# A change to a kernel

A Trainium2 kernel in Tile. Each change is traced through the code before it is run; then its result is given, and at the end why.

## The inputs

From the reference program:

~~~python
D_MODEL = 1024
BATCH = 1
SEQ = 1024
DEPTH = 2
DEC_BATCH = 8
DEC_SEQ = 8
PAST_LEN = 2048
PAGE_SIZE = 128
N_HEADS = 8
HEAD_DIM = 64
ROT_DIM = HEAD_DIM // 4
ROPE_THETA = 500000.0
CONV_WIDTH = 3
D_FF = -(-8 * D_MODEL // (3 * 256)) * 256
Q_BLOCK = 128
LN_EPS = 1e-5
SUBLN_EPS = 1e-5
ALPHA = (2 * DEPTH) ** 0.25
BETA = (8 * DEPTH) ** -0.25
SCALE = HEAD_DIM ** -0.5
ATTN_LAYER = 1
kernel_name = "hybrid_shortconv_diffattn_decoder_step"
_drawn_inputs = setup_inputs
def setup_inputs(seed: int = 0) -> dict:
    key = jax.random.key(seed)
    ks = jax.random.split(key, 24)
    D, F, f32 = D_MODEL, D_FF, jnp.float32
    n_pages = PAST_LEN // PAGE_SIZE
    n_used = DEC_BATCH * n_pages
    n_pool = n_used + max(1, n_used // 4)
    nrm = lambda k, shp: jax.random.normal(k, shp, f32)
    page_table = jax.random.permutation(ks[5], n_pool)[:n_used].astype(jnp.int32).reshape(DEC_BATCH, n_pages)
    return {
        "x_prompt": nrm(ks[0], (BATCH, SEQ, D)),
        "x_sample": nrm(ks[1], (DEC_BATCH, DEC_SEQ, D)),
        "state_conv": nrm(ks[2], (DEC_BATCH, CONV_WIDTH - 1, D)),
        "cache_k": nrm(ks[3], (n_pool, PAGE_SIZE, 2 * N_HEADS, HEAD_DIM)),
        "cache_v": nrm(ks[4], (n_pool, PAGE_SIZE, N_HEADS, 2 * HEAD_DIM)),
        "page_table": page_table,
        "w_conv_in": nrm(ks[6], (D, 3 * D)) * D ** -0.5,
        "w_conv": nrm(ks[7], (CONV_WIDTH, D)) * CONV_WIDTH ** -0.5,
        "w_conv_out": nrm(ks[8], (D, D)) * (D ** -0.5 * BETA),
        "w_qkv": nrm(ks[9], (D, 3 * D)) * D ** -0.5,
        "lambda_q1": nrm(ks[10], (HEAD_DIM,)) * 0.1,
        "lambda_k1": nrm(ks[11], (HEAD_DIM,)) * 0.1,
        "lambda_q2": nrm(ks[12], (HEAD_DIM,)) * 0.1,
        "lambda_k2": nrm(ks[13], (HEAD_DIM,)) * 0.1,
        "subln_g": 1.0 + 0.02 * nrm(ks[14], (2 * HEAD_DIM,)),
        "w_attn_out": nrm(ks[15], (D, D)) * (D ** -0.5 * BETA),
        "ln_mix_g": 1.0 + 0.02 * nrm(ks[16], (DEPTH, D)),
        "ln_mix_b": 0.02 * nrm(ks[17], (DEPTH, D)),
        "w_ffn_in": nrm(ks[18], (DEPTH, D, 2 * F)) * D ** -0.5,
        "w_ffn_out": nrm(ks[19], (DEPTH, F, D)) * (F ** -0.5 * BETA),
        "ln_ffn_g": 1.0 + 0.02 * nrm(ks[20], (DEPTH, D)),
        "ln_ffn_b": 0.02 * nrm(ks[21], (DEPTH, D)),
    }
def setup_inputs(seed=0):
    import zlib
    import numpy as np
    out = dict(_drawn_inputs(seed))
    spreads = {}
    factors = {'lambda_q1': 8.0, 'lambda_q2': 3.509, 'subln_g': 8.0}
    for name, (base, spread) in spreads.items():
        noise = np.random.default_rng([zlib.crc32(name.encode()), seed]).standard_normal(out[name].shape)
        drawn = base * np.exp(spread * noise) if base else spread * noise
        out[name] = __import__('jax').numpy.asarray(drawn.astype(out[name].dtype))
    for name, factor in factors.items():
        out[name] = (out[name] * factor).astype(out[name].dtype)
    return out
~~~

## The kernel

This version passes the check below.

~~~python
import math
from contextlib import ExitStack
from itertools import chain, cycle
import concourse.bass as bass
import concourse.tile as tile
from concourse import mybir
from concourse._compat import with_exitstack
F32 = mybir.dt.float32
F32R = mybir.dt.float32r
BF16 = mybir.dt.bfloat16
I32 = mybir.dt.int32
AF = mybir.ActivationFunctionType
ALU = mybir.AluOpType
AX = mybir.AxisListType
PSUM = bass.MemoryType.PSUM
P = 128
D = 1024
KT = D // P
NS = 64
NP = 1024
NT = NS + NP
CH = ((0, 364), (364, 362), (726, 362))
TT = (0,) + tuple(NS + P * i for i in range(NP // P))
F = 2816
FT = F // P
NSEQ = 8
DS = 8
NPAGE = 16
NH = 8
NPOOL = 160
SK = NPAGE * P
ALPHA = 4.0 ** 0.25
SCALE = 0.125
EPS = 1e-5
LAM_INIT = 0.8 - 0.6 * math.exp(-0.3)
class Ring:
    def __init__(self, *pools):
        self.pools = cycle(pools)
    def tile(self, *args, **kw):
        return next(self.pools).tile(*args, **kw)
@with_exitstack
def decoder_kernel(ctx: ExitStack, tc: tile.TileContext, i_: dict, o_: dict):
    nc = tc.nc
    PE, ACT, DVE, POOL, SP = nc.tensor, nc.scalar, nc.vector, nc.gpsimd, nc.sync
    cst = ctx.enter_context(tc.tile_pool(name="cst", bufs=1))
    rawp = ctx.enter_context(tc.tile_pool(name="rawp", bufs=3))
    wsp = ctx.enter_context(tc.tile_pool(name="wsp", bufs=9))
    sml = ctx.enter_context(tc.tile_pool(name="sml", bufs=4))
    drp = ctx.enter_context(tc.tile_pool(name="drp", bufs=1, space=bass.MemoryType.DRAM))
    ident = cst.tile([P, P], F32, name="ident")
    xTh = cst.tile([P, KT, NT], F32R, name="xTh")
    xTl = cst.tile([P, KT, NT], F32R, name="xTl")
    mhalf = cst.tile([P, 1], F32, name="mhalf")
    POOL.memset(mhalf, -0.5)
    q_dram = drp.tile([NP, D], F32, name="q_dram")
    x2_dram = drp.tile([NP, D], F32, name="x2_dram")
    s2_dram = drp.tile([P, 512], F32, name="s2_dram")
    pairs = cst.tile([P, P], F32, name="pairs")
    def fv(ap):
        return ap.bitcast(F32)
    def split_to(hi, lo, src, eng=None):
        ACT.copy(hi, src)
        (eng or DVE).tensor_tensor(lo, src, fv(hi), op=ALU.subtract)
    def load_split(src, width=D, eng=None, sub=None, lo_raw=False):
        raw = rawp.tile([P, width], F32, name="raw", tag="raw")
        (eng or SP).dma_start(raw, src)
        hi = wsp.tile([P, width], F32R, name="whi", tag="w")
        lp, tag = (rawp, "raw") if lo_raw else (wsp, "w")
        lo = lp.tile([P, width], F32R, name="wlo", tag=tag)
        split_to(hi, lo, raw, sub)
        return hi, lo, raw
    def passes(ah, al, bh, bl):
        return ((ah, bh), (ah, bl), (al, bh))
    def rstd_of(src, scale, bias):
        t = sml.tile([P, 1], F32, name="rs_t", tag="rs_t")
        n = src.shape[0]
        POOL.tensor_scalar(t[:n], src, scale, bias, op0=ALU.mult, op1=ALU.add)
        r = sml.tile([P, 1], F32, name="rs_r", tag="rs_r")
        POOL.tensor_tensor(r[:n], t[:n], mhalf[:n], op=ALU.pow)
        return r
    def in_type(pin, src, consume, chunks=CH):
        wh, wl, _ = src if isinstance(src, tuple) else load_split(src)
        for c0, cw in chunks:
            ps = pin.tile([P, 512], F32, name="pin", tag="pin")
            for k in range(KT):
                for n, (a, b) in enumerate(passes(wh, wl, xTh, xTl)):
                    PE.matmul(
                        ps[:, :cw], a[:, k * P:(k + 1) * P], b[:, k, c0:c0 + cw],
                        start=(k == 0 and n == 0), stop=(k == KT - 1 and n == 2),
                    )
            consume(c0, cw, ps[:, :cw])
    def residual(a, ps, first, s):
        if first or s is not None:
            kw = {} if s is None else {"accum_out": s}
            DVE.scalar_tensor_tensor(a, a, ALPHA if first else 1.0, ps, op0=ALU.mult, op1=ALU.add, **kw)
        else:
            DVE.tensor_tensor(a, a, ps, op=ALU.add)
    def out_type(pout, st, acts, wts, first, ln=None, at=0):
        last = len(acts) - 1
        def sample():
            ss = sml.tile([P, 1], F32, name="lsms", tag="lsms", bufs=2) if ln else None
            ps = pout.tile([P, 512], F32, name="pouts", tag="pout")
            for j, ((_, _, hs), (_, _, raw)) in enumerate(zip(acts, wts)):
                for half in range(2):
                    PE.matmul(ps[half * NS:half * NS + NS, :], hs, raw[:, half * 512:half * 512 + 512],
                              start=(j == 0), stop=(j == last), skip_group_check=True)
            residual(st["s"], ps, first, ss)
            return ln_sample(pout, st, ss, ln) if ln else iter(())
        for t in range(8):
            if t == at:
                side = sample()
            t0 = NS + t * P
            s = sml.tile([P, 2], F32, name="lsm", tag="lsm") if ln else None
            for hf in range(2):
                ps = pout.tile([P, 512], F32, name="pout", tag="pout")
                cs = slice(hf * 512, hf * 512 + 512)
                for j, ((ah, al, _), (wh, wl, _)) in enumerate(zip(acts, wts)):
                    for n, (a, b) in enumerate(passes(ah, al, wh, wl)):
                        PE.matmul(ps, a[:, t0:t0 + P], b[:, cs],
                                  start=(j == 0 and n == 0), stop=(j == last and n == 2))
                residual(st[t][:, cs], ps, first, None if s is None else s[:, hf:hf + 1])
            if ln:
                ln_prompt(st, t, s, ln)
                next(side, None)
                if t >= 2 and ln["turn"]:
                    to_xT(pout, st[t - 2], t - 2)
        if ln and ln["turn"]:
            to_xT(pout, st[6], 6)
            to_xT(pout, st[7], 7)
    def ln_prompt(st, t, s, ln):
        x = st[t]
        g, b = ln["gb"]
        nmu = sml.tile([P, 1], F32, name="nmu", tag="nmu")
        DVE.tensor_scalar(nmu, s[:, 0:1], s[:, 1:2], -1.0 / D, op0=ALU.add, op1=ALU.mult)
        junk = ln["pool"].tile([P, D], F32, name="junk", tag="gb", bufs=1)
        ss = sml.tile([P, 1], F32, name="lss", tag="lss")
        ACT.activation(junk, x, AF.Square, bias=nmu[:, 0:1], accum_out=ss)
        r = rstd_of(ss, 1.0 / D, EPS)
        if t == 7 and not ln["turn"]:
            y = st[0]
            DVE.scalar_tensor_tensor(y, x, nmu[:, 0:1], g, op0=ALU.add, op1=ALU.mult)
            for eng, cs in ((SP, slice(0, 512)), (ACT, slice(512, D))):
                DVE.scalar_tensor_tensor(y[:, cs], y[:, cs], r[:, 0:1], b[:, cs], op0=ALU.mult, op1=ALU.add)
                eng.dma_start(ln["keep"][t * P:t * P + P, cs], y[:, cs])
            return
        DVE.scalar_tensor_tensor(x, x, nmu[:, 0:1], g, op0=ALU.add, op1=ALU.mult)
        DVE.scalar_tensor_tensor(x, x, r[:, 0:1], b, op0=ALU.mult, op1=ALU.add)
        if ln["keep"] is not None:
            SP.dma_start(ln["keep"][t * P:t * P + P, :], x)
    def ln_sample(pout, st, s, ln):
        x = st["s"]
        gb = rawp.tile([P, 2, 512], F32, name="gbf", tag="raw")
        for half in range(2):
            hs = slice(half * 512, half * 512 + 512)
            for m, nm in enumerate(("ln_g", "ln_b")):
                SP.dma_start(gb[half * NS:half * NS + NS, m, :],
                             i_[nm][ln["n"]:ln["n"] + 1, hs].partition_broadcast(NS))
        yield
        ps = pout.tile([P, 1], F32, name="pln", tag="pout")
        PE.matmul(ps, pairs, s, start=True, stop=True)
        nmu = sml.tile([P, 1], F32, name="nmus", tag="nmus", bufs=2)
        DVE.tensor_scalar(nmu, ps, -1.0 / D, None, op0=ALU.mult)
        junk = ln["pool"].tile([P, D], F32, name="junk", tag="gb", bufs=1)
        ss = sml.tile([P, 1], F32, name="lsss", tag="lsss", bufs=2)
        ACT.activation(junk[:, :512], x, AF.Square, bias=nmu[:, 0:1], accum_out=ss)
        yield
        ps = pout.tile([P, 1], F32, name="pln", tag="pout")
        PE.matmul(ps, pairs, ss, start=True, stop=True)
        t = sml.tile([P, 1], F32, name="lts", tag="lts", bufs=2)
        DVE.tensor_copy(t, ps)
        r = rstd_of(t, 1.0 / D, EPS)
        POOL.tensor_scalar(x, x, nmu[:, 0:1], r[:, 0:1], op0=ALU.add, op1=ALU.mult)
        POOL.tensor_tensor(x, x, gb[:, 0, :], op=ALU.mult)
        POOL.tensor_tensor(x, x, gb[:, 1, :], op=ALU.add)
        yield
        yield
        ln["keeps"](x)
        if ln["turn"]:
            ps = pout.tile([P, 4, 2, NS], F32, name="ptrs", tag="pout")
            for j in range(4):
                PE.transpose(ps[:, j, :, :].rearrange("p h t -> p (h t)"), x[:, j * P:j * P + P], ident)
            hi, lo = (y[:, :, 0:NS].rearrange("p (h j) t -> p j h t", j=4) for y in (xTh, xTl))
            ACT.copy(hi, ps)
            DVE.tensor_tensor(lo, ps, fv(hi), op=ALU.subtract)
            if ln["turn"] == "f32":
                DVE.tensor_copy(xsT.rearrange("p (h j) t -> p j h t", j=4), ps)
    def to_xT(pout, x, t):
        cs = slice(NS + t * P, NS + t * P + P)
        for j in range(2):
            ps = pout.tile([P, 4, P], F32, name="ptr", tag="pout")
            for k in range(4):
                PE.transpose(ps[:, k, :], x[:, (4 * j + k) * P:(4 * j + k + 1) * P], ident)
            hi = xTh[:, 4 * j:4 * j + 4, cs]
            ACT.copy(hi, ps)
            DVE.tensor_tensor(xTl[:, 4 * j:4 * j + 4, cs], ps, fv(hi), op=ALU.subtract)
    def stream(pool, tag):
        st = {t: pool.tile([P, D], F32, name=f"{tag}{t}", tag=f"{tag}{t}") for t in range(8)}
        st["s"] = pool.tile([P, 512], F32, name=f"{tag}s", tag=f"{tag}s")
        return st
    def fold_load(dst, rows):
        for half in range(2):
            SP.dma_start(dst[half * NS:half * NS + NS, :], rows[:, half * 512:half * 512 + 512])
    def fold_store(rows, src):
        for half in range(2):
            SP.dma_start(rows[:, half * 512:half * 512 + 512], src[half * NS:half * NS + NS, :])
    def load_gb(pool, n):
        g = pool.tile([P, D], F32, name="lng", tag="lng")
        b = pool.tile([P, D], F32, name="lnb", tag="lnb")
        SP.dma_start(g, i_["ln_g"][n:n + 1, :].partition_broadcast(P))
        SP.dma_start(b, i_["ln_b"][n:n + 1, :].partition_broadcast(P))
        return g, b
    xsT = cst.tile([P, KT, NS], F32, name="xsT")
    with tc.tile_pool(name="accp", bufs=1) as accp, \
         ExitStack() as conv_stack, \
         tc.tile_pool(name="pout0", bufs=4, space=PSUM) as pout, \
         tc.tile_pool(name="pin0", bufs=4, space=PSUM) as pin:
        hp = conv_stack.enter_context(tc.tile_pool(name="hp", bufs=6, reuse_waits="tile"))
        tp = conv_stack.enter_context(tc.tile_pool(name="tp", bufs=1, reuse_waits="tile"))
        st = stream(accp, "acc")
        taps = accp.tile([P, KT, 3], F32, name="taps")
        stT = accp.tile([P, KT, NSEQ, 2], F32, name="stT")
        cpT = accp.tile([P, KT, 2], F32, name="cpT")
        csT = accp.tile([P, KT, NSEQ, 2], F32, name="csT")
        w1 = [rawp.tile([P, D], F32, name="raw", tag="raw"),
              wsp.tile([P, D], F32R, name="whi", tag="w"), wsp.tile([P, D], F32R, name="wlo", tag="w")]
        def first_half(n):
            cs = slice(n * 512, n * 512 + 512)
            ACT.dma_start(w1[0][:, cs], i_["wci"][1][:, cs])
            split_to(w1[1][:, cs], w1[2][:, cs], w1[0][:, cs])
        first = {1: (w1[1], w1[2], None)}
        off = 0
        for ci, (c0, cw) in enumerate(CH):
            for j in range(KT // 2):
                xr = hp.tile([P, 2, cw], F32, name="xr", tag="h")
                SP.dma_start(xr, i_["xT"][:, off:off + 2 * cw].rearrange("p (k t) -> p k t", k=2))
                off += 2 * cw
                if ci == 0 and j % 2 == 0:
                    first_half(j // 2)
                split_to(xTh[:, 2 * j:2 * j + 2, c0:c0 + cw], xTl[:, 2 * j:2 * j + 2, c0:c0 + cw], xr)
            if ci < 2:
                first[2 - 2 * ci] = load_split(i_["wci"][2 - 2 * ci])
        SP.dma_start(ident, i_["ident"])
        SP.dma_start(pairs, i_["pairs"])
        SP.dma_start(taps, i_["taps"])
        SP.dma_start(stT, i_["stT"])
        def conv_feature(f):
            gb = tp.tile([P, NT], F32, name="gb", tag="gb", bufs=1)
            gc = tp.tile([P, NT], F32, name="gc", tag="gc", bufs=1)
            u = tp.tile([P, 80 + 2 + NP], F32, name="u", tag="u", bufs=1)
            us = u[:, 0:80].rearrange("p (q s) -> p q s", s=DS + 2)
            DVE.tensor_copy(us[:, :, 0:2], stT[:, f, :, :])
            POOL.memset(u[:, 80:82], 0.0)
            def put_gb(c0, cw, ps):
                ACT.copy(gb[:, c0:c0 + cw], ps)
            def put_gc(c0, cw, ps):
                ACT.copy(gc[:, c0:c0 + cw], ps)
            def put_u(c0, cw, ps):
                s = 0
                if c0 == 0:
                    DVE.tensor_tensor(
                        us[:, :, 2:], ps[:, 0:NS].rearrange("p (q s) -> p q s", s=DS),
                        gc[:, 0:NS].rearrange("p (q s) -> p q s", s=DS), op=ALU.mult)
                    s = NS
                DVE.tensor_tensor(
                    u[:, 82 + c0 + s - NS:82 + c0 + cw - NS], ps[:, s:], gc[:, c0 + s:c0 + cw], op=ALU.mult)
            puts = ((1, put_gc), (2, put_u), (0, put_gb))
            for chunk in CH if f == 0 else (None,):
                for m, put in puts:
                    in_type(pin, first[m] if f == 0 else i_["wci"][3 * f + m], put, (chunk,) if chunk else CH)
            POOL.tensor_copy(cpT[:, f, :], u[:, 80 + NP:82 + NP])
            POOL.tensor_copy(csT[:, f, :, :], us[:, :, DS:])
            z = gc
            zs = z[:, 0:NS].rearrange("p (q s) -> p q s", s=DS)
            for a in range(3):
                sa = us[:, :, a:a + DS]
                pa = u[:, 80 + a:80 + a + NP]
                tap = taps[:, f, a:a + 1]
                if a == 0:
                    DVE.tensor_scalar(zs, sa, tap, None, op0=ALU.mult)
                    DVE.tensor_scalar(z[:, NS:], pa, tap, None, op0=ALU.mult)
                else:
                    DVE.scalar_tensor_tensor(zs, sa, tap, zs, op0=ALU.mult, op1=ALU.add)
                    DVE.scalar_tensor_tensor(z[:, NS:], pa, tap, z[:, NS:], op0=ALU.mult, op1=ALU.add)
            DVE.tensor_tensor(z, z, gb, op=ALU.mult)
            zh = hp.tile([P, NT], F32R, name="zh", tag="h")
            zl = hp.tile([P, NT], F32R, name="zl", tag="h")
            split_to(zh, zl, z)
            zf = hp.tile([P, NS], F32, name="zf", tag="hs", bufs=5)
            POOL.tensor_copy(zf, z[:, 0:NS])
            return zh, zl, zf
        def run_chunks(pout, st, sizes, feat, wout, ln, early=None):
            n = sum(sizes)
            sizes = list(sizes)
            pend = []
            for f in range(n):
                pend.append((f, feat(f)))
                if f == 1 and early is not None:
                    early()
                if f == n - 1 or len(pend) == sizes[0] + 1 and len(sizes) > 1:
                    m = sizes.pop(0)
                    now, pend = pend[:m], pend[m:]
                    wts = [load_split(wout[q]) for q, _ in now]
                    out_type(pout, st, [h for _, h in now], wts, now[0][0] == 0, ln if f == n - 1 else None)
        def load_x():
            fold_load(st["s"], i_["xn"][0:NS, :])
            for t in range(8):
                SP.dma_start(st[t], i_["xn"][NS + t * P:NS + t * P + P, :])
        def norm(n, pool, gpool, turn, keep=None, keeps=lambda x: None):
            return {"n": n, "gb": load_gb(gpool, n), "pool": pool, "turn": turn, "keep": keep, "keeps": keeps}
        run_chunks(pout, st, (2, 2, 1, 3), conv_feature, i_["wco"], norm(0, tp, accp, True), load_x)
        POOL.dma_start(o_["conv_p"], cpT)
        POOL.dma_start(o_["conv_s"], csT)
        def ffn(layer, pin, pout, hp, tp, st, ln):
            def feature(f):
                sg = tp.tile([P, NT], F32, name="sg", tag="gb", bufs=1)
                hh = hp.tile([P, NT], F32R, name="hh", tag="h")
                hl = hp.tile([P, NT], F32R, name="hl", tag="h")
                hs = hp.tile([P, NS], F32, name="hs", tag="hs", bufs=5)
                def put_g(c0, cw, ps):
                    ACT.activation(sg[:, c0:c0 + cw], ps, AF.Silu)
                def put_u(c0, cw, ps):
                    cs = slice(c0, c0 + cw)
                    hf = tp.tile([P, 364], F32, name="hf", tag="hf")
                    DVE.tensor_tensor(hf[:, :cw], ps, sg[:, cs], op=ALU.mult)
                    split_to(hh[:, cs], hl[:, cs], hf[:, :cw])
                    if c0 == 0:
                        POOL.tensor_copy(hs, hf[:, 0:NS])
                in_type(pin, i_["wfi"][layer, 2 * f], put_g)
                in_type(pin, i_["wfi"][layer, 2 * f + 1], put_u)
                return hh, hl, hs
            run_chunks(pout, st, (2,) * 9 + (4,), feature, i_["wfo"][layer], ln)
        conv_stack.close()
        with tc.tile_pool(name="hf0", bufs=8, reuse_waits="tile") as hp, \
             tc.tile_pool(name="tf0", bufs=2, reuse_waits="tile") as tp:
            ffn(0, pin, pout, hp, tp, st,
                norm(1, tp, accp, "f32", x2_dram, lambda x: SP.dma_start(s2_dram, x)))
    with tc.tile_pool(name="kvp", bufs=1, reuse_waits="tile") as kvp, \
         tc.tile_pool(name="ap", bufs=1, reuse_waits="tile") as ap, \
         tc.tile_pool(name="ap2", bufs=2, reuse_waits="tile") as ap2, \
         tc.tile_pool(name="psb", bufs=2, space=PSUM) as psb, \
         tc.tile_pool(name="pss", bufs=1, space=PSUM) as pss, \
         tc.tile_pool(name="pso", bufs=1, space=PSUM) as pso, \
         tc.tile_pool(name="ps2", bufs=2, space=PSUM) as ps2, \
         tc.manual_schedule(engines={mybir.EngineType.SP}):
        kv_slot = cycle(range(6))
        def kv_tile(name, shape, dtype=F32):
            return kvp.tile(shape, dtype, name=name, tag=f"kv{next(kv_slot)}")
        w0 = [load_split(i_["wqkv"][0, kh].rearrange("p k c -> p (k c)"), eng=POOL, lo_raw=kh == 0) for kh in range(2)]
        idb = ap2.tile([P, P], BF16, name="idb", bufs=1)
        cmask = ap2.tile([P, P], BF16, name="cmask", bufs=1)
        smask = ap.tile([P, 120], F32, name="smask")
        sel = ap.tile([P, 4], F32, name="sel")
        cmb = ap.tile([P, NS], F32, name="cmb")
        ropp = ap2.tile([P, 2, 8, 16], F32, name="ropp", bufs=1)
        rops = ap.tile([P, 2, 16], F32, name="rops")
        gs = ap2.tile([P, 1], F32, name="gs", bufs=1)
        lam6 = ap2.tile([P, 6, 64], F32, name="lam6", tag="pr", bufs=4)
        lamt = lam6[:, 0:4, :]
        ptab = ap.tile([1, NSEQ * NPAGE], I32, name="ptab")
        nlam = ap2.tile([P, 1], F32, name="nlam", bufs=1)
        lsum = ap.tile([P, 2], F32, name="lsum")
        lex = ap.tile([P, 2], F32, name="lex")
        lpr = lam6[:, 4:6, :]
        ccA = ap.tile([P, 2], F32, name="ccA")
        def constants():
            for tl, nm in ((idb, "idb"), (cmask, "cmask"), (smask, "smask"), (sel, "sel"), (cmb, "cmb"),
                           (ropp, "ropp"), (rops, "rops"), (ptab, "ptab")):
                SP.dma_start(tl, i_[nm])
            SP.dma_start(gs, i_["subg"])
            SP.dma_start(lamt, i_["lam"].partition_broadcast(P))
            DVE.tensor_scalar(gs, gs, 1.0 - LAM_INIT, None, op0=ALU.mult)
            DVE.tensor_tensor(lpr, lamt[:, 0:4:2, :], lamt[:, 1:4:2, :], op=ALU.mult)
            DVE.tensor_reduce(lsum, lpr, axis=AX.X, op=ALU.add)
            ACT.activation(lex, lsum, AF.Exp)
            DVE.tensor_tensor(nlam, lex[:, 1:2], lex[:, 0:1], op=ALU.subtract)
            DVE.tensor_scalar(nlam, nlam, LAM_INIT, None, op0=ALU.subtract)
            DVE.scalar_tensor_tensor(ccA, sel[:, 2:4], nlam[:, 0:1], sel[:, 0:2], op0=ALU.mult, op1=ALU.add)
        def rope(dst, cos, sin):
            n = dst.shape[1]
            x12 = dst[..., 0:16]
            ta = ap2.tile([P, 8, 16], F32, name="ropa", tag="ropa", bufs=1)
            tb = ap2.tile([P, 8, 16], F32, name="ropb", tag="ropb", bufs=1)
            va, vb = ta[:, :n, :], tb[:, :n, :]
            DVE.tensor_tensor(va, x12, cos, op=ALU.mult)
            DVE.tensor_tensor(vb[..., 0:8], dst[..., 8:16], sin[..., 0:8], op=ALU.mult)
            DVE.tensor_tensor(vb[..., 8:16], dst[..., 0:8], sin[..., 8:16], op=ALU.mult)
            DVE.tensor_tensor(x12, va, vb, op=ALU.add)
        vs = ap.tile([P, 512], F32, name="vs")
        qT = ap.tile([P, 4, P], F32, name="qT")
        kTs = ap.tile([P, 4, P], F32, name="kTs")
        qpads = [ap.tile([P, NH, 32], F32, name=f"qpad{n}", tag=f"qpad{n}") for n in range(2)]
        for qp in qpads:
            POOL.memset(qp, 0.0)
        def turn_qk(ty, nat):
            ps = pss.tile([P, 4, P], F32, name="pst", tag="ps")
            for j in range(4):
                PE.transpose(ps[:, j, :], nat[:, j * P:(j + 1) * P], ident)
            ACT.activation((qT, kTs)[ty], ps, AF.Copy, scale=(SCALE, 1.0)[ty])
        def sample_projections():
            pend = None
            for ty in range(3):
                psq = pso.tile([P, 512], F32, name="psq", tag="po")
                for pr in range(2):
                    for kh in range(2):
                        raws = []
                        for half in range(2):
                            raw = kv_tile("raws", [P, 4, 256])
                            SP.dma_start(raw, i_["wqkv"][3 * (2 * half + pr) + ty, kh])
                            raws.append(raw)
                        for k in range(4):
                            for half in range(2):
                                PE.matmul(
                                    psq[half * NS:half * NS + NS, pr * 256:pr * 256 + 256],
                                    xsT[:, 4 * kh + k, :], raws[half][:, k, :],
                                    start=(kh == 0 and k == 0), stop=(kh == 1 and k == 3),
                                    skip_group_check=True)
                        if pend is not None:
                            turn_qk(*pend)
                            pend = None
                        if (pr, kh) != (1, 1):
                            yield
                nat = vs if ty == 2 else ap2.tile([P, 512], F32, name="snat", tag="pr", bufs=4)
                ACT.copy(nat, psq)
                if ty < 2:
                    v4 = nat.rearrange("p (h d) -> p h d", d=64)
                    rope(v4, rops[:, 0:1, :].broadcast_to([P, 8, 16]), rops[:, 1:2, :].broadcast_to([P, 8, 16]))
                    pend = (ty, nat)
                if ty > 0:
                    for half in range(2):
                        POOL.dma_start(o_[("k_s", "v_s")[ty - 1]][:, half * 512:half * 512 + 512],
                                       nat[half * NS:half * NS + NS, :])
                yield
        def sample_attention():
            regs = {}
            def page(name, seq, p):
                if (seq, p) not in regs:
                    g4 = 4 * (p // 4)
                    base = seq * NPAGE + g4
                    _, rs = nc.values_load_multi_w_load_instructions(
                        ptab[0:1, base:base + 4], engines=[mybir.EngineType.SP],
                        min_val=0, max_val=NPOOL - 1)
                    for n in range(4):
                        regs[(seq, g4 + n)] = rs[n]
                r = regs.pop((seq, p))
                t = kv_tile(f"{name}pg", [P, NH, P])
                src = i_["ck" if name == "k" else "cv"]
                SP.dma_start(t.rearrange("p h d -> p (h d)"),
                             src[bass.ds(r, 1)].rearrange("a p f -> (a p) f"))
                return t
            def prep(seq):
                qp = qpads[seq % 2]
                q5 = qT.rearrange("p j (f q s) -> p j f q s", f=2, q=NSEQ)
                for j in range(4):
                    for c in range(2):
                        cp = slice(c * 64, c * 64 + 64)
                        o0 = (j % 2) * 16 + c * 8
                        POOL.tensor_copy(qp[cp, j:j + 5:4, o0:o0 + 8], q5[cp, j, :, seq, :])
                S = ap.tile([P, SK + NS], F32, name="S", tag="S", bufs=1)
                mx = sml.tile([P, 5], F32, name="smx", tag="smx", bufs=2)
                return qp, S, mx
            def keys(st, seq, g4, n, ps):
                qp, S, mx = st
                kp = page("k", seq, 4 * g4 + n)
                for h2 in range(2):
                    for t in range(4):
                        PE.matmul(ps[32 * t:32 * t + 32, n, :], qp[:, 2 * t + h2, :], kp[:, 2 * t + h2, :],
                                  start=(h2 == 0), stop=(h2 == 1), skip_group_check=True)
                if n == 3:
                    DVE.tensor_reduce(mx[:, g4:g4 + 1], ps, axis=AX.XY, op=ALU.max)
                    ACT.copy(S[:, g4 * 512:g4 * 512 + 512], ps.rearrange("p a b -> p (a b)"))
            def fresh(st, seq):
                qp, S, mx = st
                ps = psb.tile([P, 512], F32, name="psN", tag="pb")
                for h2 in range(2):
                    for t in range(4):
                        h = 2 * t + h2
                        PE.matmul(ps[32 * t:32 * t + 32, 0:NS], qp[:, h, :],
                                  kTs[:, h % 4, (h // 4) * NS:(h // 4) * NS + NS],
                                  start=(h2 == 0), stop=(h2 == 1), skip_group_check=True)
                DVE.tensor_tensor(S[:, SK:], ps[:, 0:NS], smask[:, 56 - 8 * seq:120 - 8 * seq], op=ALU.add)
                DVE.tensor_reduce(mx[:, 4:5], S[:, SK:], axis=AX.X, op=ALU.max)
            def softmax(st, seq):
                qp, S, mx = st
                nm = sml.tile([P, 1], F32, name="snm", tag="snm", bufs=2)
                DVE.tensor_reduce(nm, mx, axis=AX.X, op=ALU.max, negate=True)
                l5 = sml.tile([P, 5], F32, name="sl5", tag="sl5", bufs=2)
                for g4 in range(5):
                    Sg = S[:, g4 * 512:min(g4 * 512 + 512, SK + NS)]
                    ACT.activation(Sg, Sg, AF.Exp, bias=nm[:, 0:1], accum_out=l5[:, g4:g4 + 1])
                    if g4 == 1 or g4 == 3:
                        yield
                l = sml.tile([P, 1], F32, name="sl", tag="sl", bufs=2)
                DVE.tensor_reduce(l, l5, axis=AX.X, op=ALU.add)
                rl = sml.tile([P, 1], F32, name="srl", tag="srl", bufs=2)
                DVE.reciprocal(rl, l)
                cf = sml.tile([P, 2], F32, name="scf", tag="scf", bufs=2)
                DVE.tensor_scalar(cf, ccA, rl[:, 0:1], None, op0=ALU.mult)
                PT = ap.tile([P, NPAGE, P], F32, name="PT", tag="PT", bufs=1)
                PN = ap.tile([P, P], F32, name="PN", tag="PN", bufs=1)
                S2 = ap2.tile([P, 2, NS], F32, name="S2", tag="S2", bufs=1)
                POOL.tensor_copy(S2, S[:, SK:].rearrange("p (a k) -> p a k", a=1).broadcast_to([P, 2, NS]))
                sv[seq] = (S, S2, PT, PN, cf)
                yield
            def turn(sv, g4):
                S, S2, PT, PN, cf = sv
                if g4 < 4:
                    ps = psb.tile([P, 4, P], F32, name="psT", tag="pb")
                    for n in range(4):
                        c0 = (4 * g4 + n) * P
                        PE.transpose(ps[:, n, :], S[:, c0:c0 + P], ident)
                    (ACT.copy if g4 % 2 else DVE.tensor_copy)(PT[:, 4 * g4:4 * g4 + 4, :], ps)
                else:
                    ps = psb.tile([P, P], F32, name="psTN", tag="pb")
                    PE.transpose(ps, S2.rearrange("p a k -> p (a k)"), ident)
                    ACT.copy(PN, ps)
            def weigh(sv, seq, p, O):
                PT = sv[2]
                vp = page("v", seq, p)
                for t in range(4):
                    PE.matmul(O[32 * t:32 * t + 32, :], PT[:, p, 32 * t:32 * t + 32],
                              vp[:, 2 * t:2 * t + 2, :].rearrange("p h d -> p (h d)"),
                              start=(p == 0), stop=False, skip_group_check=True)
            def gather(sv, O):
                PN, cf = sv[3], sv[4]
                for t in range(4):
                    hs = slice((t // 2) * NS, (t // 2) * NS + NS)
                    PE.matmul(O[32 * t:32 * t + 32, :], PN[hs, 32 * t:32 * t + 32],
                              vs[hs, (t % 2) * 256:(t % 2) * 256 + 256],
                              start=False, stop=True, skip_group_check=True)
                os_ = ap2.tile([P, P], F32, name="osel", tag="osel", bufs=1)
                DVE.tensor_scalar(os_, O[:, 0:P], cf[:, 0:1], None, op0=ALU.mult)
                DVE.scalar_tensor_tensor(os_, O[:, P:], cf[:, 1:2], os_, op0=ALU.mult, op1=ALU.add)
                return os_
            def combine(os_):
                ps = psb.tile([NS, P], F32, name="psC", tag="pb")
                PE.matmul(ps, cmb, os_, start=True, stop=True)
                sq = ap2.tile([P, P], F32, name="sq", tag="sq", bufs=1)
                ss = sml.tile([P, 1], F32, name="sss", tag="sss", bufs=2)
                ACT.activation(sq[:NS], ps, AF.Square, accum_out=ss[:NS])
                on = ap2.tile([P, P], F32, name="son", tag="osel", bufs=1)
                ACT.copy(on[:NS], ps)
                return on, rstd_of(ss[:NS], 1.0 / P, EPS)
            def emit(onr, seq):
                on, r = onr
                POOL.tensor_scalar(on[:NS], on[:NS], r[:NS, 0:1], None, op0=ALU.mult)
                pt = psb.tile([P, NH, DS], F32, name="psOT", tag="pb")
                PE.transpose(pt.rearrange("p h s -> p (h s)"), on[:NS], ident[:NS, :NS])
                DVE.tensor_scalar(xsT[:, :, seq * DS:seq * DS + DS], pt, gs[:, 0:1], None, op0=ALU.mult)
            VLAG = 2
            st, sv, O, os_, on, ps = {}, {}, {}, {}, {}, None
            for g in range((NSEQ + 1) * NPAGE + VLAG + 6):
                seq, p = divmod(g, NPAGE)
                if 1 <= seq <= NSEQ and p < 2:
                    next(soft)
                if 1 <= seq <= NSEQ and 2 <= p <= 4:
                    for g4 in ((0, 1), (2, 3), (4,))[p - 2]:
                        turn(sv[seq - 1], g4)
                vseq, vp = divmod(g - NPAGE - VLAG, NPAGE)
                if 0 <= vseq < NSEQ:
                    if vp == 0:
                        O[vseq] = pso.tile([P, 256], F32, name="psO", tag="po")
                    weigh(sv[vseq], vseq, vp, O[vseq])
                    if vp == NPAGE - 1:
                        os_[vseq] = gather(sv[vseq], O[vseq])
                if seq < NSEQ:
                    if p == 0:
                        st[seq] = prep(seq)
                    if p % 4 == 0:
                        ps = pss.tile([P, 4, P], F32, name="psS", tag="ps")
                    keys(st[seq], seq, p // 4, p % 4, ps)
                    if p == 6:
                        fresh(st[seq], seq)
                    if p == NPAGE - 1:
                        soft = softmax(st[seq], seq)
                        next(soft)
                if vseq >= 1 and vp == 1:
                    on[vseq - 1] = combine(os_[vseq - 1])
                if vseq >= 1 and vp == 4:
                    emit(on[vseq - 1], vseq - 1)
                yield
        samp = chain(sample_projections(), sample_attention())
        credit = [0.0]
        def step(x):
            credit[0] += x
            while credit[0] >= 1.0:
                credit[0] -= 1.0
                next(samp, None)
        RATE3 = 0.76
        with tc.manual_schedule(engines={mybir.EngineType.PE}):
            for pr in range(4):
                for ty, dst in enumerate((q_dram, o_["k_p"], o_["v_p"])):
                    his, los = [], []
                    for kh in range(2):
                        hi, lo, _ = w0[kh] if pr == ty == 0 else load_split(
                        i_["wqkv"][3 * pr + ty, kh].rearrange("p k c -> p (k c)"), eng=POOL)
                        his.append(hi)
                        los.append(lo)
                    for tg in range(2):
                        nat = ap2.tile([P, 4, 256], F32, name="nat", tag="pr", bufs=4)
                        first = pr == ty == tg == 0
                        ps = [None] * 4
                        for kh, t in [(kh, t) for kh in range(2) for t in range(4)] if first else [(None, t) for t in range(4)]:
                            t0 = TT[1 + 4 * tg + t]
                            if t % 2 == 0 and not kh:
                                ps[t] = ps[t + 1] = ps2.tile([P, 2, 512], F32, name="psqkv", tag="s2")
                            for k in range(KT) if kh is None else range(4 * kh, 4 * kh + 4):
                                cs = slice((k % 4) * 256, (k % 4) * 256 + 256)
                                for n, (a, b_) in enumerate(passes(xTh, xTl, his[k // 4], los[k // 4])):
                                    PE.matmul(ps[t][:, t % 2, :256], a[:, k, t0:t0 + P], b_[:, cs],
                                              start=(k == 0 and n == 0), stop=(k == KT - 1 and n == 2),
                                              skip_group_check=True)
                            if kh == 0:
                                continue
                            if t % 2:
                                ACT.copy(nat[:, t - 1:t + 1, :], ps[t][:, :, :256])
                            if first and t == 1:
                                constants()
                            if not first:
                                step(1 if pr == 0 and ty < 2 else RATE3)
                        if ty < 2:
                            for t in range(4):
                                rope(nat[:, t, :].rearrange("p (h d) -> p h d", d=64),
                                     ropp[:, 0, 4 * tg + t:4 * tg + t + 1, :].broadcast_to([P, 4, 16]),
                                     ropp[:, 1, 4 * tg + t:4 * tg + t + 1, :].broadcast_to([P, 4, 16]))
                        rows = slice(tg * 512, tg * 512 + 512)
                        cols = slice(pr * 256, pr * 256 + 256)
                        POOL.dma_start(dst[rows, cols].rearrange("(t p) c -> p t c", p=P), nat)
        def head_load(h):
            cols = slice(h * P, h * P + P)
            out = []
            for src, nm in ((q_dram, "qn"), (o_["k_p"], "kn"), (o_["v_p"], "vn")):
                t = (rawp if nm != "vn" else ap2).tile([P, KT, P], F32, name=nm, tag="raw" if nm != "vn" else "vn")
                POOL.dma_start(t, src[:, cols].rearrange("(t p) c -> p t c", p=P))
                out.append(t)
            return out
        def head_turn(nat):
            out = []
            for t, sc in zip(nat[:2], (SCALE, 1.0)):
                th = wsp.tile([P, KT, P], F32R, name="qth", tag="w")
                tl = wsp.tile([P, KT, P], F32R, name="qtl", tag="w")
                out.append((th, tl))
                for j in range(2):
                    ps = psb.tile([P, 4, P], F32, name="pstr", tag="pb")
                    for k in range(4):
                        PE.transpose(ps[:, k, :], t[:, 4 * j + k, :], ident)
                    js = slice(4 * j, 4 * j + 4)
                    ACT.activation(th[:, js, :], ps, AF.Copy, scale=sc)
                    DVE.scalar_tensor_tensor(tl[:, js, :], ps, sc, fv(th[:, js, :]), op0=ALU.mult, op1=ALU.subtract)
                    yield out
        def scores(q, k, i):
            n = (i + 1) * P
            nb = 1 if n <= 512 else 2
            w = n // nb
            kf = [x.rearrange("p t c -> p (t c)") for x in k]
            nms = sml.tile([P, 2], F32, name="pnm", tag="pnm")
            l = sml.tile([P, 2], F32, name="pl", tag="pl")
            Ps = []
            ps = pt = None
            svs = []
            for c in range(2):
                if nb == 2 or c == 0:
                    ps = ps2.tile([P, 2, 512], F32, name="psS2", tag="s2")
                    pt = ap2.tile([P, NP], F32, name="pexp", tag="pr", bufs=4)
                svs.append(ps[:, :, :w] if nb == 2 else ps[:, c:c + 1, :w])
                Ps.append((svs[c], pt[:, :n] if nb == 2 else pt[:, c * 512:c * 512 + n]))
            for bk in range(nb):
                for m, (a, b_) in enumerate(passes(q[0], q[1], kf[0], kf[1])):
                    for c in range(2):
                        cp = slice(c * 64, c * 64 + 64)
                        PE.matmul(svs[c][:, bk, :], a[cp, i, :], b_[cp, bk * w:bk * w + w],
                                  start=(m == 0), stop=(m == 2), skip_group_check=True)
            for c in range(2):
                PE.matmul(svs[c][:, nb - 1, w - P:w], idb, cmask, start=False, stop=True, skip_group_check=True)
                if nb == 2:
                    DVE.tensor_reduce(nms[:, c:c + 1], svs[c], axis=AX.XY, op=ALU.max, negate=True)
                elif c == 1:
                    DVE.tensor_reduce(nms, ps[:, :, :w], axis=AX.X, op=ALU.max, negate=True)
                step(RATE4)
            for c in range(2):
                sv, pv = Ps[c]
                ACT.activation(pv.rearrange("p (b w) -> p b w", b=nb), sv, AF.Exp,
                               bias=nms[:, c:c + 1], accum_out=l[:, c:c + 1])
            ls, Ps = l, [p_ for _, p_ in Ps]
            rl = sml.tile([P, 2], F32, name="prl", tag="prl")
            DVE.reciprocal(rl, ls)
            r1 = rl[:, 0:1]
            rr = sml.tile([P, 1], F32, name="prr", tag="prr")
            DVE.scalar_tensor_tensor(rr, ls[:, 0:1], rl[:, 1:2], nlam, op0=ALU.mult, op1=ALU.mult)
            DVE.scalar_tensor_tensor(Ps[0], Ps[1], rr[:, 0:1], Ps[0], op0=ALU.mult, op1=ALU.add)
            return r1, Ps[0]
        def mixed(h, i, r1, A, vn, ost):
            aT = ap2.tile([P, KT, P], F32, name="aT", tag="aT", bufs=1)
            for g4 in range(0, i + 1, 4):
                m = min(4, i + 1 - g4)
                ps = psb.tile([P, 4, P], F32, name="psaT", tag="pb")
                for k in range(m):
                    PE.transpose(ps[:, k, :], A[:, (g4 + k) * P:(g4 + k + 1) * P], ident)
                (ACT.copy if g4 == 0 else DVE.tensor_copy)(aT[:, g4:g4 + m, :], ps[:, :m, :])
            return h, i, r1, aT, vn, ost
        def values(h, i, r1, aT, vn, ost):
            po = psb.tile([P, P], F32, name="pso", tag="pb")
            for k in range(i + 1):
                PE.matmul(po, aT[:, k, :], vn[:, k, :], start=(k == 0), stop=(k == i))
            m = i % 4
            sq = ap2.tile([P, P], F32, name="sq", tag="sq", bufs=1)
            DVE.tensor_copy(ost[0][:, m, :], po)
            ACT.activation(sq, ost[0][:, m, :], AF.Square, scale=r1, accum_out=ost[1][:, m:m + 1])
            POOL.tensor_copy(ost[1][:, 4 + m:5 + m], r1)
            if m == 3:
                on, sr = ost
                r = sml.tile([P, 4], F32, name="prs", tag="prs")
                POOL.tensor_scalar(r, sr[:, 0:4], 1.0 / P, EPS, op0=ALU.mult, op1=ALU.add)
                POOL.tensor_tensor(r, r, mhalf[:, 0:1].broadcast_to([P, 4]), op=ALU.pow)
                POOL.tensor_tensor(r, r, sr[:, 4:8], op=ALU.mult)
                for k in range(4):
                    POOL.tensor_scalar(on[:, k, :], on[:, k, :], r[:, k:k + 1], None, op0=ALU.mult)
                return h, i, on
        def place(h, i, on):
            ps = psb.tile([P, 4, P], F32, name="psoT", tag="pb")
            for k in range(4):
                PE.transpose(ps[:, k, :], on[:, k, :], ident)
            cs = slice(NS + i // 4 * 512, NS + i // 4 * 512 + 512)
            pv = ps.rearrange("p a b -> p (a b)")
            ACT.activation(xTh[:, h, cs], pv, AF.Copy, scale=gs[:, 0:1])
            DVE.scalar_tensor_tensor(xTl[:, h, cs], pv, gs[:, 0:1], fv(xTh[:, h, cs]), op0=ALU.mult, op1=ALU.subtract)
        RATE4 = 0.72
        todo, late = [], [None] * 3
        nat = head_load(0)
        for turned in head_turn(nat):
            pass
        for h in range(NH):
            (q, k), vn = turned, nat[2]
            if h + 1 < NH:
                nat = head_load(h + 1)
                turn = head_turn(nat)
            for n in range(8):
                i = (n + 4) % 8
                if n % 4 == 0:
                    ost = (ap2.tile([P, 4, P], F32, name="ost", tag="ost", bufs=2),
                           ap2.tile([P, 8], F32, name="osr", tag="osr", bufs=3))
                m = mixed(*todo.pop(0)) if len(todo) == 2 else None
                todo.append((h, i, *scores(q, k, i), vn, ost))
                late.append(values(*m) if m else None)
                done = late.pop(0)
                if done:
                    place(*done)
                if n >= 4 and h + 1 < NH:
                    turned = next(turn)
        for x in todo:
            m = mixed(*x)
            late.append(values(*m))
        for done in late:
            if done:
                place(*done)
        step(200)
    with tc.tile_pool(name="accq", bufs=1, reuse_waits="tile") as accp, \
         tc.tile_pool(name="hq", bufs=8, reuse_waits="tile") as hp, \
         tc.tile_pool(name="tq", bufs=2, reuse_waits="tile") as tp, \
         tc.tile_pool(name="pin1", bufs=2, space=PSUM, reuse_waits="tile") as pin_a, \
         tc.tile_pool(name="pout1", bufs=2, space=PSUM, reuse_waits="tile") as pout_a, \
         tc.tile_pool(name="pout2", bufs=2, space=PSUM, reuse_waits="tile") as pout_b, \
         tc.tile_pool(name="pin2", bufs=2, space=PSUM, reuse_waits="tile") as pin_b:
        pin = Ring(pin_a, pin_a, pin_b, pin_b)
        pout = Ring(pout_a, pout_a, pout_b, pout_b)
        st = stream(accp, "acq")
        SP.dma_start(st["s"], s2_dram)
        for t in range(8):
            SP.dma_start(st[t], x2_dram[t * P:t * P + P, :])
        for q, heads in enumerate((range(0, 2), range(2, 4), range(4, 8))):
            wts = [load_split(i_["wao"][h]) for h in heads]
            out_type(pout if q else pout_a, st, [(xTh[:, h, :], xTl[:, h, :], xsT[:, h, :]) for h in heads], wts, q == 0,
                     norm(2, tp, accp, True) if q == 2 else None, 4 if q == 0 else 0)
        ffn(1, pin, pout, hp, tp, st, norm(3, tp, accp, False, o_["y_p"], lambda x: fold_store(o_["y_s"], x)))
_OUTS = {
    "y_p": (NP, D), "y_s": (NS, D), "conv_p": (P, KT, 2), "k_p": (NP, D), "v_p": (NP, D),
    "conv_s": (P, KT, NSEQ, 2), "k_s": (NS, D), "v_s": (NS, D),
}
def _layout(inp):
    import ml_dtypes
    import numpy as np
    c = np.ascontiguousarray
    g = {k: np.asarray(v) for k, v in inp.items()}
    x = np.concatenate([g["x_sample"].reshape(NS, D), g["x_prompt"].reshape(NP, D)], 0)
    a = {"xn": c(x)}
    xt = x.T.reshape(KT, P, NT)
    a["xT"] = c(np.concatenate(
        [xt[2 * j:2 * j + 2, :, c0:c0 + cw].transpose(1, 0, 2).reshape(P, 2 * cw)
         for c0, cw in CH for j in range(KT // 2)], 1))
    a["taps"] = c(g["w_conv"].T.reshape(KT, P, 3).transpose(1, 0, 2))
    a["stT"] = c(g["state_conv"].transpose(2, 0, 1).reshape(KT, P, NSEQ, 2).transpose(1, 0, 2, 3))
    def in_tiles(w, groups):
        n = w.shape[1] // groups // P
        return c(w.reshape(KT, P, groups, n, P).transpose(3, 2, 1, 0, 4).reshape(n * groups, P, KT * P))
    a["wci"] = in_tiles(g["w_conv_in"], 3)
    a["wco"] = c(g["w_conv_out"].reshape(KT, P, D))
    a["wfi"] = c(np.stack([in_tiles(g["w_ffn_in"][l], 2) for l in range(2)]))
    a["wfo"] = c(g["w_ffn_out"].reshape(2, FT, P, D))
    a["wqkv"] = c(g["w_qkv"].reshape(2, 4, P, 3, 4, 256).transpose(4, 3, 0, 2, 1, 5).reshape(12, 2, P, 4, 256))
    a["wao"] = c(g["w_attn_out"].reshape(KT, P, D))
    a["ln_g"] = c(np.stack([g["ln_mix_g"][0], g["ln_ffn_g"][0], g["ln_mix_g"][1], g["ln_ffn_g"][1]]))
    a["ln_b"] = c(np.stack([g["ln_mix_b"][0], g["ln_ffn_b"][0], g["ln_mix_b"][1], g["ln_ffn_b"][1]]))
    a["subg"] = c(g["subln_g"].reshape(P, 1))
    a["lam"] = c(np.stack([g["lambda_q1"], g["lambda_k1"], g["lambda_q2"], g["lambda_k2"]])[None])
    a["ptab"] = c(g["page_table"].reshape(1, -1))
    a["ck"] = c(g["cache_k"].reshape(NPOOL, P, NH, P).transpose(0, 3, 2, 1).reshape(NPOOL, P, D))
    a["cv"] = c(g["cache_v"].reshape(NPOOL, P, D))
    f32 = np.float32
    a["ident"] = np.eye(P, dtype=f32)
    a["pairs"] = np.tile(np.eye(NS, dtype=f32), (2, 2))
    a["idb"] = np.eye(P).astype(ml_dtypes.bfloat16)
    qi, ki = np.arange(P)[:, None], np.arange(P)[None, :]
    a["cmask"] = np.where(ki <= qi, 0.0, -1e30).astype(ml_dtypes.bfloat16)
    r = np.arange(P)
    h2, cc, s = (r // 16) % 2, (r // 8) % 2, r % 8
    j = np.arange(120)[None, :] - 56
    a["smask"] = np.where((j >= 0) & (j <= s[:, None]), 0.0, -1e30).astype(f32)
    a["sel"] = np.stack([(h2 == 0) & (cc == 0), (h2 == 1) & (cc == 0),
                         (h2 == 0) & (cc == 1), (h2 == 1) & (cc == 1)], 1).astype(f32)
    m = (2 * (r // 32) + h2) * DS + s
    a["cmb"] = (m[:, None] == np.arange(NS)[None, :]).astype(f32)
    inv = np.power(f32(500000.0), (-np.arange(0, 16, 2, dtype=f32) / f32(16)).astype(f32)).astype(f32)
    def table(pos):
        ang = (pos.astype(f32)[:, None] * inv[None, :]).astype(f32)
        co, si = np.cos(ang).astype(f32), np.sin(ang).astype(f32)
        return np.concatenate([co, co], 1), np.concatenate([-si, si], 1)
    co, si = table(np.arange(NP))
    a["ropp"] = c(np.stack([co, si]).reshape(2, 8, P, 16).transpose(2, 0, 1, 3))
    co, si = table(SK + r % DS)
    a["rops"] = c(np.stack([co, si], 1))
    return a
def kernel(**inputs):
    import numpy as np
    import concourse.bacc as bacc
    from concourse.bass_utils import run_bass_kernel_spmd
    arrays = _layout(inputs)
    nc = bacc.Bacc("TRN2", target_bir_lowering=False, num_devices=1)
    ins = {k: nc.dram_tensor(k, v.shape, mybir.dt.from_np(v.dtype), kind="ExternalInput").ap()
           for k, v in arrays.items()}
    outs = {k: nc.dram_tensor(k, s, F32, kind="ExternalOutput").ap() for k, s in _OUTS.items()}
    with tile.TileContext(nc) as tc:
        decoder_kernel(tc, ins, outs)
    r = run_bass_kernel_spmd(nc, [arrays], core_ids=[0]).results[0]
    c = np.ascontiguousarray
    return (
        r["y_p"].reshape(1, NP, D),
        r["y_s"].reshape(NSEQ, DS, D),
        c(r["conv_p"].transpose(2, 1, 0)).reshape(1, 2, D),
        r["k_p"].reshape(1, NP, 2 * NH, 64),
        r["v_p"].reshape(1, NP, NH, P),
        c(r["conv_s"].transpose(2, 3, 1, 0)).reshape(NSEQ, 2, D),
        r["k_s"].reshape(NSEQ, DS, 2 * NH, 64),
        r["v_s"].reshape(NSEQ, DS, NH, P),
    )
~~~

## The check

Each version is built for the chip and then run in the instruction-level simulator with its race detector on. The run must end, and the outputs must be finite and agree with the reference within bounds. A version can fail by a data race, a semaphore race, a deadlock, NaN or inf, wrong values, a read of memory that it has not written, or a refusal by the build. The simulator fills memory that was never written with NaN and refuses most reads of bytes that still belong to an earlier tile. Tile gives a tile its slot at its first write; tiles of one tag take their slots in the order in which the code first writes them, while other ready work may be reordered; a deadlock over slots is found when the kernel is built.

## Change 1, to the kernel above

~~~diff
--- before.py
+++ after.py
@@ -669,13 +669,16 @@
                         cp = slice(c * 64, c * 64 + 64)
                         PE.matmul(svs[c][:, bk, :], a[cp, i, :], b_[cp, bk * w:bk * w + w],
                                   start=(m == 0), stop=(m == 2), skip_group_check=True)
+            for c, r in ((0, 0), (1, 1), (0, 1), (1, 0)):
+                rp = slice(r * 64, r * 64 + 64)
+                PE.matmul(svs[c][:, nb - 1, w - P:w], idb[rp, :], cmask[rp, :], start=False, stop=(c != r),
+                          skip_group_check=True)
             for c in range(2):
-                PE.matmul(svs[c][:, nb - 1, w - P:w], idb, cmask, start=False, stop=True, skip_group_check=True)
                 if nb == 2:
                     DVE.tensor_reduce(nms[:, c:c + 1], svs[c], axis=AX.XY, op=ALU.max, negate=True)
                 elif c == 1:
                     DVE.tensor_reduce(nms, ps[:, :, :w], axis=AX.X, op=ALU.max, negate=True)
-                step(RATE4)
+            step(2 * RATE4)
             for c in range(2):
                 sv, pv = Ps[c]
                 ACT.activation(pv.rearrange("p (b w) -> p b w", b=nb), sv, AF.Exp,
~~~

### Trace

1. One hunk, in `scores`, with three edits.
- The single mask matmul per `c` (`idb, cmask`, K=128) becomes four K=64 matmuls over `(c, r)` = (0,0), (1,1), (0,1), (1,0). They read `idb[rp, :]` and `cmask[rp, :]` and write `svs[c][:, nb-1, w-P:w]` in `psS2` tiles (pool `ps2`, tag `s2`).
- The mask matmuls now all precede the `tensor_reduce` calls.
- Two `step(RATE4)` calls become one `step(2 * RATE4)` after both reduces.

2. Values. A matmul gives `lhsT.T @ rhs`. For r=0, `idb[0:64, :]` is [64,128], so output partition m receives `cmask[m]` for m<64 and zero for m≥64. For r=1 the halves swap. Each `c` gets both r=0 and r=1, so the sum equals `idb.T @ cmask`. All four use `start=False`, and the score matmuls (`start=(m == 0)`) have already set the written-bits on those columns, so they accumulate. `stop=(c != r)` marks the third and fourth, the last for each `c`. The arithmetic is the same as before.

3. Operands. Both are bf16 SBUF tiles, both start at partition 0 or both at 64, and the output spans 128 PSUM partitions in fp32 over 128 columns. The Trainium skill ("TensorE: Matmul & The Clock Gate") says the row tile position follows the operands' start partition, so r=0 is row tile 0 and r=1 is row tile 64. `idb` and `cmask` are loaded in `constants()`, called during the first projection, long before `scores`. These operands are legal and written.

4. Banks. A `psS2` tile is [P,2,512] fp32, two banks.
- i=4 (first trip): n=640, nb=2, w=320. Each `c` has its own tile, T0 and T1. The mask goes to bank 1 of each, columns 192:320.
- i=7: w=512, columns 384:512, same banks.
- i=0: nb=1, w=128, one tile. c=0 is bank 0, c=1 is bank 1, columns 0:128.
- i=3 (last trip): w=512, columns 384:512.

Call c=0's target bank A and c=1's bank B. They differ in every trip.

5. Writers per bank before the change. The score matmuls use `cp = slice(c * 64, c * 64 + 64)`, so A is written only from row tile 0 and B only from row tile 64. The old mask matmul spans all 128 rows, overlapping the row group of every earlier writer. Neither A nor B saw two disjoint row tiles within a trip.

6. PE sequence after the change, at the end of a trip:
- s0: A, rows 0-63 (m=2)
- s1: B, rows 64-127 (m=2)
- M1: A, rows 0-63
- M2: B, rows 64-127
- M3: A, rows 64-127
- M4: B, rows 0-63

Neighbours in the queue always target different banks. But A is now written by M1 from row tile 0 and by M3 from row tile 64, on the same columns and all four quadrants. B likewise gets M2 (row tile 64) and M4 (row tile 0).

7. Does anything order M3 after M1's writes? The Trainium skill ("PSUM — Partial Sum Buffer") states that different row tiles cannot access one bank at the same time, that software must synchronise them, and that such writes raise the collision error. Tile gives two TensorE instructions queue order only, with no semaphore. No other engine's instruction sits between M1 and M3, since the reduces now come after M4.

8. Could M2 serve as a fence? M3 shares rows 64-127 with M2, so it is plausibly held behind M2, and M2 is issued after M1. The tensor engine page says matmuls start and end in program order, yet those on different row groups run concurrently, starting about 4 ns apart. In-order ending does not make M3's start follow M1's completion, and results keep draining into PSUM after the last column enters. The chain M1→M2 is a cross-tile overlap, not a completion edge. For M2 against M4 on B, the step M3→M4 is again cross-tile. The separation rests on timing alone, and no line closes it.

9. Readers. `tensor_reduce` on `svs[c]` and the Exp activation are cross-engine reads of the tile, for which Tile emits waits after M3 and M4. With nb=1 the reduce reads `ps[:, :, :w]` after all four. These are ordered.

10. `step`. Credit per call of `scores` is 1.44 in both versions. Sample steps that once fell between the two reduces now follow both. They use `pss`, `pso`, `psb`, `kvp`, tags `S`, `PT`, `osel`, `sq`, and allocate no `s2` tile. Their position relative to `mixed`, `values`, `place` and the Exp activations is unchanged, so the allocation order for `pb`, `sq` and `pr` stays as it was. No slot cycle arises, and no space grows.

11. Weighing. Values, operand legality, initialisation and slot order close. The one open fault is two unsynchronised TensorE writes from disjoint row tiles into one bank, M1/M3 and M2/M4, present from h=0, i=4 onward on every schedule. A pass would need the intervening matmul to count as ordering. A refusal at build is less likely, as no printed line indicates one. The forecast is a PSUM bank conflict reported as a data race.

Verdict before the run: it fails with a data race (chance of passing: 27 in 100).

### Result

The version failed with a data race.

~~~text
PsumBankConflict: PSUM bank conflict (core 0): PE WRITE(psS2_14420) and the earlier PE WRITE(psS2_14420) both use PSUM bank 5, partitions 0-31, and nothing orders them: the earlier instruction is PE instruction #9734 and engine PE is only synchronized with PE instructions through #9716. PSUM collision: two Tensor Engine matmuls from different row tiles (stationary operands at SBUF partitions 0 and 64, tiling mode 64x128) write the same PSUM bank quadrant (partitions 0-127 and 0-127) without ordering. The PE array runs different row tiles of one tiling mode concurrently; on trn2 this is NRT error 1004 (PSUM_COLLISION) at 4 or more fp32 columns per matmul and silently wrong sums at 1-2 columns.
Prior Instruction I-14436 :  PE Matmult out=[dt.float32@psS2_14420_set+704:[[1024, 128], [1, 128]]] in=[dt.bfloat16@cmask_9063_set:[[128, 64], [1, 128]], dt.bfloat16@idb_9062_set:[[128, 64], [1, 128]]] start_tensor_calc=False stop_tensor_calc=False tile_size=(64, 128) tile_position=(0, 0) ldweights=False 
Current Instruction I-14438 :  PE Matmult out=[dt.float32@psS2_14420_set+704:[[1024, 128], [1, 128]]] in=[dt.bfloat16@cmask_9063_set+8192:[[128, 64], [1, 128]], dt.bfloat16@idb_9062_set+8192:[[128, 64], [1, 128]]] start_tensor_calc=False stop_tensor_calc=True tile_size=(64, 128) tile_position=(64, 0) ldweights=False  update:S[PE_49]+=14
~~~

## Trying a fix

Steps 6 and 7 found it: I-14436 is M1 (row tile 0), I-14438 is M3 (row tile 64); both start at element 704, i=4's 512 + 192, bank 5. M2 and M4 repeat it. Here each `c` is to keep its own row tile, so each half needs both mask blocks.

~~~diff
--- before.py
+++ after.py
@@ -347,5 +347,5 @@
             return kvp.tile(shape, dtype, name=name, tag=f"kv{next(kv_slot)}")
         w0 = [load_split(i_["wqkv"][0, kh].rearrange("p k c -> p (k c)"), eng=POOL, lo_raw=kh == 0) for kh in range(2)]
-        idb = ap2.tile([P, P], BF16, name="idb", bufs=1)
+        idb = ap2.tile([P, P + NS], BF16, name="idb", bufs=1)
         cmask = ap2.tile([P, P], BF16, name="cmask", bufs=1)
         smask = ap.tile([P, 120], F32, name="smask")
@@ -670,8 +670,8 @@
                         PE.matmul(svs[c][:, bk, :], a[cp, i, :], b_[cp, bk * w:bk * w + w],
                                   start=(m == 0), stop=(m == 2), skip_group_check=True)
-            for c, r in ((0, 0), (1, 1), (0, 1), (1, 0)):
-                rp = slice(r * 64, r * 64 + 64)
-                PE.matmul(svs[c][:, nb - 1, w - P:w], idb[rp, :], cmask[rp, :], start=False, stop=(c != r),
-                          skip_group_check=True)
+            for r, c in ((0, 0), (0, 1), (1, 0), (1, 1)):
+                cp = slice(c * 64, c * 64 + 64)
+                PE.matmul(svs[c][:, nb - 1, w - P + r * 64:w], idb[cp, NS - r * 64:NS - r * 64 + P],
+                          cmask[cp, :P - r * 64], start=False, stop=True, skip_group_check=True)
             for c in range(2):
                 if nb == 2:
@@ -811,7 +811,7 @@
     a["ident"] = np.eye(P, dtype=f32)
     a["pairs"] = np.tile(np.eye(NS, dtype=f32), (2, 2))
-    a["idb"] = np.eye(P).astype(ml_dtypes.bfloat16)
+    a["idb"] = np.tile(np.eye(NS, P + NS, k=NS), (2, 1)).astype(ml_dtypes.bfloat16)
     qi, ki = np.arange(P)[:, None], np.arange(P)[None, :]
-    a["cmask"] = np.where(ki <= qi, 0.0, -1e30).astype(ml_dtypes.bfloat16)
+    a["cmask"] = np.where(ki <= qi % NS, 0.0, -1e30).astype(ml_dtypes.bfloat16)
     r = np.arange(P)
     h2, cc, s = (r // 16) % 2, (r // 8) % 2, r % 8
~~~

Bank A now receives score and mask writes only from row tile 0, and bank B only from row tile 64. Window 64:192 of `idb` places the upper 64 mask rows; window 0:128 places the lower triangle in the last 64 columns, so the sum is the old mask. `idb` grows by 128 bytes per partition; a count of the attention pools leaves about 768 below 208 KiB. The remaining risk is a fault hidden behind the collision. Chance of passing: 88 in 100.

The patched version passed the check.

The run confirms that the collision is gone and the values hold; the patched version was not run on a chip. The patch cures the fault: in each trip the mask's row tile follows `c`, as the scores' does, and the K=64 split and the merged `step` stay. It gives up 128 bytes per partition. With each tile padded to 32 bytes, a recount leaves about 672 bytes before that growth and 544 after it, so the forecast's 768 is too high. No other place needs mending.

## Why change 1 failed

The rule stands in the message and in the Trainium skill ("PSUM — Partial Sum Buffer"): software must synchronise different row tiles that write one bank. Before the change the score matmuls' `cp` gave each bank one row tile in a trip, and the mask matmul took all 128 rows.

On a chip, overlap at 128 columns would give error 1004. Whether this pair overlaps with a matmul between them is not run.

The trace in hindsight. Steps 6 and 7 decided it, and they hold: each bank gets two row tiles with queue order only between them. The result settles step 8's doubt for the checker: M2 does not count as a fence, and the build did not refuse the kernel. Step 8's "plausibly held behind M2" was a guess about chip timing and stays open. The message does not name the second pair, M2/M4 on bank B; the patched version does not have it.

To carry over. When matmuls read fewer than 128 partitions, as after this split into halves, list for each PSUM bank the start partitions of the operands of every matmul that writes it. Writes from two different row tiles of one tiling mode to one bank quadrant need ordering, and a matmul to another bank placed between them does not supply it.
